# A change to a kernel

A Trainium2 kernel in Tile. Each change is traced through the code before it is run; then its result is given, and at the end why.

## The reference

~~~python
import jax, jax.numpy as jnp
from jax import lax
import numpy as np
D_MODEL = 2048
BATCH = 1
SEQ = 512
DEPTH = 1
PLE_DIM = 256
MIX_WIDTH = D_MODEL
HG_KEY = 128
HG_VAL = 128
HG_WIDTH = MIX_WIDTH // 2
HG_HEADS = HG_WIDTH // HG_KEY
ATT_HEAD_DIM = 128
ATT_WIDTH = MIX_WIDTH - HG_WIDTH
ATT_HEADS = ATT_WIDTH // ATT_HEAD_DIM
DILATED_BRANCHES = ((128, 1), (512, 4), (2048, 16))
ATT_BLOCK = 128
CHUNK = 64
D_FF = 5632
CONV_WIDTH = 3
EPS = 1e-6
IN_SIZES = (HG_WIDTH, HG_WIDTH, HG_WIDTH, HG_WIDTH, ATT_WIDTH, ATT_WIDTH, ATT_WIDTH)
IN_COLS = sum(IN_SIZES)
kernel_name = 'hymba_style_hgrn2_dilated_attn_trunk'
def rms_norm(x, w):
    x32 = x.astype(jnp.float32)
    y = x32 * lax.rsqrt(jnp.mean(x32 * x32, axis=-1, keepdims=True) + EPS)
    return (y * w.astype(jnp.float32)).astype(x.dtype)
def hgrn2_mixer(q_raw, f_raw, i_raw, g_raw, lb, norm_w):
    B, S, _ = q_raw.shape
    f32 = jnp.float32
    q = jax.nn.silu(q_raw.astype(f32)).reshape(B, S, HG_HEADS, HG_KEY)
    lbh = lb.astype(f32).reshape(HG_HEADS, HG_KEY)
    f = lbh + (1.0 - lbh) * jax.nn.sigmoid(f_raw.astype(f32).reshape(B, S, HG_HEADS, HG_KEY))
    k = 1.0 - f
    logf = jnp.log(f)
    v = i_raw.astype(f32).reshape(B, S, HG_HEADS, HG_VAL)
    n_chunks = S // CHUNK
    def to_chunks(t):
        return t.reshape(B, n_chunks, CHUNK, HG_HEADS, t.shape[-1]).transpose(1, 0, 3, 2, 4)
    qc, kc, vc = to_chunks(q), to_chunks(k), to_chunks(v)
    bc = jnp.cumsum(to_chunks(logf), axis=3)
    causal = jnp.tril(jnp.ones((CHUNK, CHUNK), dtype=bool))
    def step(state, xs):
        qt, kt, vt, bt = xs
        inter = jnp.einsum('bhck,bhkv->bhcv', qt * jnp.exp(bt), state)
        rel = bt[:, :, :, None, :] - bt[:, :, None, :, :]
        decay = jnp.exp(jnp.where(causal[:, :, None], rel, -jnp.inf))
        scores = jnp.einsum('bhtk,bhsk,bhtsk->bhts', qt, kt, decay)
        intra = jnp.einsum('bhts,bhsv->bhtv', scores, vt)
        b_last = bt[:, :, -1, :]
        new_state = jnp.exp(b_last)[..., None] * state + jnp.einsum(
            'bhsk,bhsv->bhkv', kt * jnp.exp(b_last[:, :, None, :] - bt), vt)
        return new_state, inter + intra
    s0 = jnp.zeros((B, HG_HEADS, HG_KEY, HG_VAL), f32)
    _, oc = lax.scan(step, s0, (qc, kc, vc, bc))
    o = oc.transpose(1, 0, 3, 2, 4).reshape(B, S, HG_HEADS, HG_VAL)
    o = o * lax.rsqrt(jnp.mean(o * o, axis=-1, keepdims=True) + EPS)
    o = o.reshape(B, S, HG_WIDTH) * norm_w.astype(f32) * jax.nn.silu(g_raw.astype(f32))
    return o.astype(q_raw.dtype)
def dilated_branch(q, k, v, window, dilation):
    B, Sp, H, E = q.shape
    span = window // dilation
    nb = Sp // dilation // ATT_BLOCK
    def to_blocks(t):
        return t.reshape(B, nb, ATT_BLOCK, dilation, H, E).transpose(0, 3, 4, 1, 2, 5)
    def with_prev(t):
        prev = jnp.pad(t[:, :, :, :-1], ((0, 0), (0, 0), (0, 0), (1, 0), (0, 0), (0, 0)))
        return jnp.concatenate([prev, t], axis=4)
    qb = to_blocks(q)
    kw, vw = with_prev(to_blocks(k)), with_prev(to_blocks(v))
    s = jnp.einsum('brhnqe,brhnke->brhnqk', qb, kw) * (E ** -0.5)
    qi = jnp.arange(ATT_BLOCK)[:, None]
    kj = jnp.arange(2 * ATT_BLOCK)[None, :]
    dist = ATT_BLOCK + qi - kj
    blk = jnp.arange(nb)[:, None, None]
    valid = (dist >= 0) & (dist <= span) & ((blk > 0) | (kj >= ATT_BLOCK)[None])
    s = jnp.where(valid, s, -jnp.inf)
    lse = jax.nn.logsumexp(s, axis=-1)
    o = jnp.einsum('brhnqk,brhnke->brhnqe', jnp.exp(s - lse[..., None]), vw)
    o = o.transpose(0, 3, 4, 1, 2, 5).reshape(B, Sp, H, E)
    lse = lse.transpose(0, 3, 4, 1, 2).reshape(B, Sp, H)
    return o, lse
def dilated_attention_mixer(q_raw, k_raw, v_raw):
    B, S, _ = q_raw.shape
    unit = ATT_BLOCK * max(d for _, d in DILATED_BRANCHES)
    Sp = -(-S // unit) * unit
    def prep(t):
        t = t.astype(jnp.float32).reshape(B, S, ATT_HEADS, ATT_HEAD_DIM)
        return jnp.pad(t, ((0, 0), (0, Sp - S), (0, 0), (0, 0)))
    q, k, v = prep(q_raw), prep(k_raw), prep(v_raw)
    branches = [dilated_branch(q, k, v, w, d) for w, d in DILATED_BRANCHES]
    outs = jnp.stack([o for o, _ in branches])
    lses = jnp.stack([l for _, l in branches])
    wts = jax.nn.softmax(lses, axis=0)
    o = jnp.einsum('nbsh,nbshe->bshe', wts, outs)[:, :S]
    return o.reshape(B, S, ATT_WIDTH).astype(q_raw.dtype)
def conv_gated_mlp(u, w_up, conv_w, conv_b, w_down):
    S = u.shape[1]
    up = u @ w_up
    pad = jnp.pad(up, ((0, 0), (CONV_WIDTH - 1, 0), (0, 0)))
    up = conv_b + sum(pad[:, j:j + S] * conv_w[j] for j in range(CONV_WIDTH))
    gate, val = jnp.split(up, 2, axis=-1)
    return (jax.nn.gelu(gate, approximate=True) * val) @ w_down
def setup_inputs(seed: int = 0) -> dict:
    key = jax.random.key(seed)
    ks = jax.random.split(key, 20)
    f32 = jnp.float32
    def nrm(k, shape, scale):
        return jax.random.normal(k, shape, f32) * scale
    def gain(k, shape):
        return 1.0 + 0.05 * jax.random.normal(k, shape, f32)
    L = DEPTH
    return {
        'x': nrm(ks[0], (BATCH, SEQ, D_MODEL), 1.0),
        'p': nrm(ks[1], (DEPTH, BATCH, SEQ, PLE_DIM), 1.0),
        'ln_mix_pre': gain(ks[2], (L, D_MODEL)),
        'w_in': nrm(ks[3], (L, D_MODEL, IN_COLS), D_MODEL ** -0.5),
        'lb_logits': nrm(ks[4], (L, HG_WIDTH), 0.1),
        'hgrn_norm': gain(ks[5], (L, HG_WIDTH)),
        'w_out': nrm(ks[6], (L, MIX_WIDTH, D_MODEL), MIX_WIDTH ** -0.5),
        'ln_mix_post': gain(ks[7], (L, D_MODEL)),
        'ln_ffn_pre': gain(ks[8], (L, D_MODEL)),
        'w_up': nrm(ks[9], (L, D_MODEL, 2 * D_FF), D_MODEL ** -0.5),
        'conv_w': nrm(ks[10], (L, CONV_WIDTH, 2 * D_FF), CONV_WIDTH ** -0.5),
        'conv_b': nrm(ks[11], (L, 2 * D_FF), 0.02),
        'w_down': nrm(ks[12], (L, D_FF, D_MODEL), D_FF ** -0.5),
        'ln_ffn_post': gain(ks[13], (L, D_MODEL)),
        'w_pe': nrm(ks[14], (L, PLE_DIM, D_MODEL), PLE_DIM ** -0.5),
        'w_pg': nrm(ks[15], (L, D_MODEL, D_MODEL), D_MODEL ** -0.5),
    }
def reference(x, p, ln_mix_pre, w_in, lb_logits, hgrn_norm, w_out, ln_mix_post,
              ln_ffn_pre, w_up, conv_w, conv_b, w_down, ln_ffn_post, w_pe, w_pg):
    lb_all = jnp.cumsum(jax.nn.softmax(lb_logits.astype(jnp.float32), axis=0), axis=0)
    lb_all = lb_all - lb_all[0]
    split_at = [int(c) for c in np.cumsum(IN_SIZES)[:-1]]
    h = x
    for l in range(DEPTH):
        u = rms_norm(h, ln_mix_pre[l])
        hq, hf, hi, hg, aq, ak, av = jnp.split(u @ w_in[l], split_at, axis=-1)
        o_rec = hgrn2_mixer(hq, hf, hi, hg, lb_all[l], hgrn_norm[l])
        o_att = dilated_attention_mixer(aq, ak, av)
        mixed = jnp.concatenate([o_rec, o_att], axis=-1) @ w_out[l]
        h = h + rms_norm(mixed, ln_mix_post[l])
        y = conv_gated_mlp(rms_norm(h, ln_ffn_pre[l]), w_up[l], conv_w[l], conv_b[l], w_down[l])
        h = h + rms_norm(y, ln_ffn_post[l])
        h = h + (p[l] @ w_pe[l]) * jax.nn.sigmoid(h @ w_pg[l])
    return h
_drawn_inputs = setup_inputs
def setup_inputs(seed=0):
    import zlib
    import numpy as np
    out = dict(_drawn_inputs(seed))
    spreads = {}
    factors = {'conv_b': 3.571}
    for name, (base, spread) in spreads.items():
        noise = np.random.default_rng([zlib.crc32(name.encode()), seed]).standard_normal(out[name].shape)
        drawn = base * np.exp(spread * noise) if base else spread * noise
        out[name] = __import__('jax').numpy.asarray(drawn.astype(out[name].dtype))
    for name, factor in factors.items():
        out[name] = (out[name] * factor).astype(out[name].dtype)
    return out
~~~

## The kernel

This version passes the check below. Parts that the changes do not touch are left out, as marked.

~~~python
from contextlib import ExitStack
import numpy as np
import concourse.bass as bass
import concourse.tile as tile
from concourse import mybir
from concourse.masks import make_identity
from concourse._compat import with_exitstack
F32 = mybir.dt.float32
F32R = mybir.dt.float32r
BF16 = mybir.dt.bfloat16
I32 = mybir.dt.int32
AF = mybir.ActivationFunctionType
ALU = mybir.AluOpType
PSUM = bass.MemoryType.PSUM
P = 128
S = 512
D = 2048
TT = S // P
KB = D // P
DFF = 5632
NFB = DFF // P
HG = 8
AH = 8
CH = 64
EPS = 1e-6
SCALE = P ** -0.5
# ... lines 27 to 46 left out
    return np.stack(out, axis=1).astype(np.int32)
@with_exitstack
def trunk(ctx, tc, x, p, ln_mix_pre, w_in, lb_logits, hgrn_norm, w_out, ln_mix_post,
# ... lines 50 to 54 left out
    const = ctx.enter_context(tc.tile_pool(name="const", bufs=1))
    rawp = ctx.enter_context(tc.tile_pool(name="rawp", bufs=2))
    splitp = ctx.enter_context(tc.tile_pool(name="splitp", bufs=4))
    slots = ctx.enter_context(tc.tile_pool(name="slots", bufs=1))
    mix_dram = tc.dram_tile([HG + AH, P, S], F32, name="mix_dram")
    h_dram = tc.dram_tile([S, D], F32, name="h_dram")
    ident = const.tile([P, P], F32, name="ident")
    make_identity(nc, ident)
    neg_half = const.tile([P, TT], F32, name="neg_half")
    nc.gpsimd.memset(neg_half, -0.5)
    def power(dst, ss, n, count):
        nc.gpsimd.tensor_scalar(ss, ss, 1.0 / count, EPS, op0=ALU.mult, op1=ALU.add)
# ... lines 67 to 75 stand in the diff
            lo = splitp.tile([P, step, ncol], F32R, tag="lo", name=f"lo_{name}_{k0}")
            with tc.high_priority(PRI_W):
# ... lines 78 to 85 stand in the diff
                for b in range(nblk):
# ... lines 87 to 96 stand in the diff
        for u in range(nkb // unit):
            for k0, step, hi, lo in weight_unit(w, r0 + u * unit * P, c0, unit, S, f"{name}_{u}"):
                for t, cols in enumerate(toks):
                    for i in range(step):
                        kb = u * unit + k0 + i
                        ah, al = act(kb)
                        nc.tensor.matmul(ps[t], ah[:, cols], hi[:, i, :], start=kb == 0, stop=False)
                        nc.tensor.matmul(ps[t], ah[:, cols], lo[:, i, :], start=False, stop=False)
                        nc.tensor.matmul(ps[t], al[:, cols], hi[:, i, :], start=False, stop=kb == nkb - 1)
        return ps
    def slot_view(tiles, per):
        return lambda kb: (tiles[kb // per][:, kb % per, 0, :], tiles[kb // per][:, kb % per, 1, :])
    full = [slice(t * P, (t + 1) * P) for t in range(TT)]
    half = [slice(0, P), slice(P, 2 * P)]
# ... lines 111 to 120 stand in the diff
    oml_c = const.tile([P, HG], F32, name="oml_c")
    norm_c = const.tile([P, HG], F32, name="norm_c")
    zeros = const.tile([P, S], BF16, name="zeros")
    nc.gpsimd.memset(zeros, 0.0)
    ones = const.tile([P, 1], F32, name="ones")
    nc.gpsimd.memset(ones, 1.0)
    with tc.tile_pool(name="pre", bufs=2) as pre:
        ln_b = pre.tile([P, D], F32, bufs=1, name="ln_b")
# ... lines 129 to 155 stand in the diff
        nc.vector.tensor_copy(lg, hps[:, :HG])
        dl = pre.tile([P, HG], F32, bufs=1, name="dl")
        nc.vector.tensor_tensor(dl, lg, lg, op=ALU.subtract)
        nc.scalar.activation(dl, dl, AF.Exp)
        inv = pre.tile([P, HG], F32, bufs=1, name="inv")
        nc.vector.reciprocal(inv, dl)
        nc.vector.tensor_tensor(dl, dl, inv, op=ALU.mult)
        nc.vector.tensor_tensor(lb_c, dl, dl, op=ALU.subtract)
# ... lines 164 to 178 stand in the diff
        nc.gpsimd.memset(reset.rearrange("p (c k) -> p c k", k=CH)[:, :, 0:1], 0.0)
# ... lines 180 to 186 stand in the diff
                with tc.high_priority(PRI_E):
                    nc.scalar.copy(v.rearrange("p a b -> p (a b)"), ps[t])
# ... lines 189 to 195 stand in the diff
                with tc.high_priority(PRI_E):
                    sg = hg.tile([P, S], F32, tag="sg", bufs=3, name=f"qs{pr}_{j}")
                    nc.scalar.activation(sg, ps[j], AF.Sigmoid)
                    nc.vector.tensor_tensor(q, ps[j], sg, op=ALU.mult)
# ... lines 200 to 206 stand in the diff
                g = hg.tile([P, S], F32, tag="g", bufs=3, name=f"g{pr}_{j}")
                with tc.high_priority(PRI_E):
                    sg = hg.tile([P, S], F32, tag="sg", bufs=3, name=f"gs{pr}_{j}")
                    nc.scalar.activation(sg, ps[j], AF.Sigmoid)
                    nc.vector.scalar_tensor_tensor(g, ps[j], norm_c[:, hh : hh + 1], sg, op0=ALU.mult, op1=ALU.mult)
# ... lines 212 to 218 stand in the diff
                k = hg.tile([P, S], F32, tag="k", bufs=3, name=f"k{pr}_{j}")
                b = hg.tile([P, S], F32, tag="b", bufs=3, name=f"b{pr}_{j}")
                with tc.high_priority(PRI_E):
                    f = hg.tile([P, S], F32, tag="sg", bufs=3, name=f"fs{pr}_{j}")
                    nc.scalar.activation(f, ps[j], AF.Sigmoid)
                    nc.vector.tensor_scalar(f, f, oml_c[:, hh : hh + 1], lb_c[:, hh : hh + 1], op0=ALU.mult, op1=ALU.add)
# ... lines 225 to 230 left out
        def mix(hh, q, k, b, g, vs):
            n = f"m{hh}"
            hl = hh % 4
            chunks = lambda ap: ap.rearrange("p (c k) -> p c k", k=CH)
# ... lines 235 to 241 stand in the diff
            diag = sc[:, 0:13:4, :]
            dsb = hg.tile([P, TT], F32, tag="dsb", name=f"{n}_dsb")
            nc.vector.tensor_copy(dsb, dps[:, :TT])
            nc.vector.tensor_tensor(
                diag, ident.unsqueeze(1).to_broadcast([P, TT, P]), dsb.unsqueeze(2).to_broadcast([P, TT, P]), op=ALU.mult
            )
            for li, h in enumerate(LEVELS):
                d = hg.tile([P, 2, S], F32, tag="d", bufs=2, name=f"{n}_d{h}")
                if h == 2:
# ... lines 251 to 253 left out
                    dk = d[:, 1, :].rearrange("p (a e) -> p a e", e=4)
                    nc.vector.tensor_tensor(dq, bv, ref, op=ALU.subtract)
                    nc.vector.tensor_scalar(d[:, 1, :], d[:, 0, :], -1.0, None, op0=ALU.mult)
# ... lines 257 to 263 stand in the diff
                        diag, lmask[:, li, :].unsqueeze(1).to_broadcast([P, TT, P]), sps
                    )
                    continue
# ... lines 267 to 270 left out
                zl, zr = sp(z)[:, :, 0, :], sp(z)[:, :, 1, :]
                nc.vector.tensor_tensor(zl, ref, bl, op=ALU.subtract)
                nc.vector.tensor_tensor(zr, br, ref, op=ALU.subtract)
# ... lines 274 to 280 stand in the diff
                        start=True, stop=True,
                    )
                nc.vector.copy_predicated(
# ... lines 284 to 292 left out
            nc.vector.tensor_tensor(
                chunks(e[:, 1, :]), bc[:, :, CH - 1 : CH].to_broadcast([P, S // CH, CH]), bc, op=ALU.subtract
            )
            nc.scalar.activation(e[:, 0, :], b, AF.Exp)
            nc.scalar.activation(e[:, 1, :], e[:, 1, :], AF.Exp)
            nc.scalar.activation(ec, bc[:, :, CH - 1], AF.Exp)
# ... lines 299 to 305 stand in the diff
                    ke[:, t * P : t * P + CH], qe[:, t * P + CH : (t + 1) * P], start=True, stop=True,
                )
            nc.vector.tensor_copy(diag[0:CH, :, CH:P], xps[0:CH, 0:2, :].rearrange("p a (b c) -> p (a b) c", c=CH))
            odd = lambda ap: ap.rearrange("p (a e k) -> p a e k", e=2, k=CH)[:, :, 1, :]
            even = lambda ap: ap.rearrange("p (a e k) -> p a e k", e=2, k=CH)[:, :, 0, :]
            ecv = ec.rearrange("p (a e) -> p a e", e=2)
            nc.vector.tensor_tensor(odd(qe), odd(qe), ecv[:, :, 0:1].to_broadcast([P, TT, CH]), op=ALU.mult)
            nc.vector.tensor_tensor(even(ke), even(ke), ecv[:, :, 1:2].to_broadcast([P, TT, CH]), op=ALU.mult)
            nc.tensor.matmul(xps[:, 2, :], ke[:, full[0]], qe[:, full[1]], start=True, stop=True)
            nc.tensor.matmul(xps[:, 3, :], ke[:, full[2]], qe[:, full[3]], start=True, stop=True)
# ... lines 316 to 327 stand in the diff
                    nc.tensor.matmul(
                        ops[:, t, :], sc[:, 4 * s + t - s, :], vs[s][:, hl, :],
                        start=False, stop=s == t, skip_group_check=True,
                    )
            ss = hg.tile([P, TT], F32, tag="ss", name=f"{n}_ss")
            rs = hg.tile([P, TT], F32, tag="rs", name=f"{n}_rs")
            on = hg.tile([P, TT, P], F32, tag="on", bufs=2, name=f"{n}_on")
            for t in range(TT):
                nc.scalar.activation(on[:, t, :], ops[:, t, :], AF.Square, accum_out=ss[:, t : t + 1])
# ... lines 337 to 365 stand in the diff
                with tc.high_priority(PRI_E):
# ... lines 367 to 453 stand in the diff
                t = th * 2 + j
                st = wo.tile([P, 8], F32, tag="st", bufs=4, name=f"st{th}_{j}")
                nc.vector.tensor_reduce(st[:, 0:1], sq[j][:, 0:4], axis=mybir.AxisListType.X, op=ALU.add)
                power(st[:, 1:2], st[:, 0:1], 1, D)
# ... lines 458 to 465 left out
                nc.vector.tensor_reduce(st[:, 2:3], sq[j][:, 4:8], axis=mybir.AxisListType.X, op=ALU.add)
                power(st[:, 3:4], st[:, 2:3], 1, D)
                for n in range(4):
                    nn = slice(n * 512, (n + 1) * 512)
                    u2 = wo.tile([P, S], F32, tag="u2", name=f"u2{t}_{n}")
# ... lines 471 to 477 stand in the diff
    u2_act = slot_view(u2T, 4)
# ... lines 479 to 487 stand in the diff
            col = lambda j: conv_c[:, j, c : c + 1]
            nc.scalar.activation(t, ps, AF.Identity, bias=col(3), scale=col(2))
# ... lines 490 to 497 stand in the diff
                    t = conv(ps[j], pr * 2 + j, f"cg{pr}_{j}")
                    g = ml.tile([P, S], F32, tag="gate", bufs=4, name=f"gate{pr}_{j}")
                    nc.scalar.activation(g, t, AF.Gelu_apprx_tanh)
# ... lines 501 to 507 stand in the diff
            for j in range(2):
                with tc.high_priority(PRI_E):
                    t = conv(ps[j], NFB + pr * 2 + j, f"cv{pr}_{j}")
                    nc.vector.tensor_tensor(t, t, gates[j], op=ALU.mult)
                    b = (pr % 2) * 2 + j
                    split_to(gT[g][:, b, 0, :], gT[g][:, b, 1, :], t)
        def accumulate(ps, t, n, g):
            nn = slice(n * 512, (n + 1) * 512)
            with tc.high_priority(PRI_E):
                if g == 0:
                    nc.scalar.copy(yacc[:, t, nn], ps)
                else:
                    nc.vector.tensor_tensor(yacc[:, t, nn], yacc[:, t, nn], ps, op=ALU.add)
# ... lines 521 to 562 stand in the diff
                junk = fin.tile([P, S], F32, tag="junk", bufs=1, name=f"fj{t}_{n}")
                nc.scalar.activation(junk, yacc[:, t, nn], AF.Square, accum_out=st[:, n : n + 1])
            nc.vector.tensor_reduce(st[:, 4:5], st[:, 0:4], axis=mybir.AxisListType.X, op=ALU.add)
            power(st[:, 5:6], st[:, 4:5], 1, D)
            for n in range(4):
                nn = slice(n * 512, (n + 1) * 512)
                hp = fin.tile([P, S], F32, tag="hp", name=f"hp{t}_{n}")
# ... lines 570 to 590 stand in the diff
                        sg = fin.tile([P, S], F32, tag="sg", name=f"sg{t}_{n}")
                        nc.scalar.activation(sg, pg[j], AF.Sigmoid)
                        nc.vector.tensor_tensor(sg, sg, pe[j], op=ALU.mult)
                        nc.vector.tensor_tensor(sg, sg, yacc[:, t, nn], op=ALU.add)
# ... lines 595 to 599 left out
def kernel(**inputs):
# ... lines 601 to 605 left out
    for name in _INS + list(consts):
        a = np.ascontiguousarray(inputs[name] if name in inputs else consts[name])
        arrays[f"in_{name}"] = a
        args.append(nc.dram_tensor(f"in_{name}", a.shape, mybir.dt.from_np(a.dtype), kind="ExternalInput").ap())
    args.append(nc.dram_tensor("out_0", (1, S, D), F32, kind="ExternalOutput").ap())
# ... lines 611 to 614 left out
~~~

## The check

Each version is built for the chip and then run in the instruction-level simulator with its race detector on. The run must end, and the outputs must be finite and agree with the reference within bounds. A version can fail by a data race, a semaphore race, a deadlock, NaN or inf, wrong values, a read of memory that it has not written, or a refusal by the build. The simulator fills memory that was never written with NaN and refuses most reads of bytes that still belong to an earlier tile. Tile gives a tile its slot at its first write; tiles of one tag take their slots in the order in which the code first writes them, while other ready work may be reordered; a deadlock over slots is found when the kernel is built. The race detector takes semaphore waits and drains, with what follows from them, as order. Queue order serves between TensorE's matmuls and transposes, except in the row-tile case below; on another engine it does not order a compute instruction's write after an earlier compute instruction's read, whatever the distance. It also counts as data races, when nothing orders them, two engines on one PSUM bank and 32-partition quadrant, reads included; two matmuls from different row tiles of one tiling mode into one bank and quadrant; and two Pool instructions in which different Q7 cores both read or both write the same 16 partitions, the cores being counted from each operand's start partition. A wait on an engine's compute instruction covers its earlier compute instructions. Most reads of SBUF or PSUM bytes last written under another tensor's name are refused, padding included.

## Change 1, to the kernel above

~~~diff
--- before.py
+++ after.py
@@ -67,9 +67,15 @@
         nc.gpsimd.tensor_tensor(dst, ss, neg_half[:, :n], op=ALU.pow)
     def act_slot(tag, name, tokens=S):
         return slots.tile([P, D // tokens, 2, tokens], F32R, tag=tag, name=name)
-    def weight_unit(w, r0, c0, nk, ncol, name):
+    loaded = {}
+    def load_unit(w, r0, c0, nk, ncol, name):
         raw = rawp.tile([P, nk, ncol], F32, tag="raw", name=f"raw_{name}")
         nc.sync.dma_start(raw, w[r0 : r0 + nk * P, c0 : c0 + ncol].rearrange("(k p) n -> p k n", p=P))
+        loaded[name] = raw
+    def weight_unit(w, r0, c0, nk, ncol, name):
+        if name not in loaded:
+            load_unit(w, r0, c0, nk, ncol, name)
+        raw = loaded.pop(name)
         step = max(1, nk // 2)
         for k0 in range(0, nk, step):
             hi = splitp.tile([P, step, ncol], F32R, tag="hi", name=f"hi_{name}_{k0}")
@@ -78,8 +84,9 @@
                 nc.scalar.copy(hi, raw[:, k0 : k0 + step, :])
                 nc.vector.tensor_tensor(lo, raw[:, k0 : k0 + step, :], hi.bitcast(F32), op=ALU.subtract)
             yield k0, step, hi, lo
-    def project_cols(w, c0, nblk, act, pool, name):
-        ps = [pool.tile([P, S], F32, tag="acc", name=f"ps_{name}_{b}") for b in range(nblk)]
+    def project_cols(w, c0, nblk, act, pool, name, tok=slice(0, S), ps=None):
+        if ps is None:
+            ps = [pool.tile([P, S], F32, tag="acc", name=f"ps_{name}_{b}") for b in range(nblk)]
         nk = 16 // nblk
         for u in range(KB // nk):
             for k0, step, hi, lo in weight_unit(w, u * nk * P, c0, nk, nblk * P, f"{name}_{u}"):
@@ -87,10 +94,11 @@
                     cols = slice(b * P, (b + 1) * P)
                     for i in range(step):
                         kb = u * nk + k0 + i
-                        ah, al = act(kb)
-                        nc.tensor.matmul(ps[b], hi[:, i, cols], ah, start=kb == 0, stop=False)
-                        nc.tensor.matmul(ps[b], hi[:, i, cols], al, start=False, stop=False)
-                        nc.tensor.matmul(ps[b], lo[:, i, cols], ah, start=False, stop=kb == KB - 1)
+                        ah, al = (a[:, tok] for a in act(kb))
+                        o = ps[b][:, tok]
+                        nc.tensor.matmul(o, hi[:, i, cols], ah, start=kb == 0, stop=False)
+                        nc.tensor.matmul(o, hi[:, i, cols], al, start=False, stop=False)
+                        nc.tensor.matmul(o, lo[:, i, cols], ah, start=False, stop=kb == KB - 1)
         return ps
     def project_rows(w, r0, c0, nkb, act, toks, pool, name, tag="acc", unit=4):
         ps = [pool.tile([P, S], F32, tag=tag, name=f"ps_{name}_{t}") for t in range(len(toks))]
@@ -111,10 +119,11 @@
     def split_to(hi_out, lo_out, src):
         nc.scalar.copy(hi_out, src)
         nc.vector.tensor_tensor(lo_out, src, hi_out.bitcast(F32), op=ALU.subtract)
+    C_Q, C_F, C_I, C_G = 0, 1024, 2048, 3072
+    C_AQ, C_AK, C_AV = 4096, 5120, 6144
     uT = [act_slot(f"A{i}", f"uT{i}") for i in range(4)]
-    mixer = ctx.enter_context(ExitStack())
-    acc1 = mixer.enter_context(tc.tile_pool(name="acc1", bufs=4, space=PSUM))
-    aux1 = mixer.enter_context(tc.tile_pool(name="aux1", bufs=4, space=PSUM))
+    acc = ctx.enter_context(tc.tile_pool(name="acc", bufs=4, space=PSUM))
+    aux = ctx.enter_context(tc.tile_pool(name="aux", bufs=4, space=PSUM))
     cols_c = const.tile([P, 4 * 2 * NFB], F32, name="cols_c")
     conv_c = cols_c.rearrange("p (j c) -> p j c", j=4)
     lb_c = const.tile([P, HG], F32, name="lb_c")
@@ -129,27 +138,50 @@
         xts = []
         for t in range(TT):
             xt = pre.tile([P, D], F32, tag="xt", bufs=4, name=f"xt{t}")
-            nc.sync.dma_start(xt, x[0, t * P : (t + 1) * P, :])
+            for c in range(0, D, D if t else S):
+                w = D if t else S
+                nc.sync.dma_start(xt[:, c : c + w], x[0, t * P : (t + 1) * P, c : c + w])
             xts.append(xt)
             if t == 0:
                 nc.sync.dma_start(ln_b, ln_mix_pre[0:1, :].partition_broadcast(P))
+            if t < 2:
+                load_unit(w_in[0], t * S, C_I, 4, S, f"hi0_{t}")
         for t in range(TT):
             xs = pre.tile([P, D], F32, tag="xs", name=f"xs{t}")
             ss = pre.tile([P, 1], F32, tag="ss", name=f"ss{t}")
             rs = pre.tile([P, 1], F32, tag="rs", name=f"rs{t}")
-            nc.scalar.activation(xs, xts[t], AF.Square, accum_out=ss)
+            if t == 0:
+                s4 = pre.tile([P, 4], F32, bufs=1, name="s4")
+                for g in range(4):
+                    gg = slice(g * S, (g + 1) * S)
+                    nc.scalar.activation(xs[:, gg], xts[t][:, gg], AF.Square, accum_out=s4[:, g : g + 1])
+                nc.vector.tensor_reduce(ss, s4, axis=mybir.AxisListType.X, op=ALU.add)
+            else:
+                nc.scalar.activation(xs, xts[t], AF.Square, accum_out=ss)
+            ahead = 3 if t else 0
+            xl = [None] * 4
+            for g in range(ahead):
+                gg = slice(g * S, (g + 1) * S)
+                xl[g] = pre.tile([P, S], F32, tag="xl", bufs=6, name=f"xl{t}_{g}")
+                nc.gpsimd.tensor_tensor(xl[g], xts[t][:, gg], ln_b[:, gg], op=ALU.mult)
             power(rs, ss, 1, D)
-            nc.vector.scalar_tensor_tensor(xs, xts[t], rs[:, 0:1], ln_b, op0=ALU.mult, op1=ALU.mult)
             for g in range(4):
-                ps = aux1.tile([P, 4, P], F32, tag="aux", name=f"xtr{t}_{g}")
+                gg = slice(g * S, (g + 1) * S)
+                if g < ahead:
+                    nc.vector.tensor_scalar(xs[:, gg], xl[g], rs[:, 0:1], None, op0=ALU.mult)
+                else:
+                    nc.vector.scalar_tensor_tensor(
+                        xs[:, gg], xts[t][:, gg], rs[:, 0:1], ln_b[:, gg], op0=ALU.mult, op1=ALU.mult
+                    )
+                ps = aux.tile([P, 4, P], F32, tag="aux", name=f"xtr{t}_{g}")
                 for i in range(4):
                     kb = g * 4 + i
                     nc.tensor.transpose(ps[:, i, :], xs[:, kb * P : (kb + 1) * P], ident)
                 split_to(uT[g][:, :, 0, full[t]], uT[g][:, :, 1, full[t]], ps)
         hrow = pre.tile([2 * HG, P], F32, bufs=1, name="hrow")
-        nc.sync.dma_start(hrow[0:HG, :], lb_logits.rearrange("a (h k) -> (a h) k", k=P))
-        nc.sync.dma_start(hrow[HG : 2 * HG, :], hgrn_norm.rearrange("a (h k) -> (a h) k", k=P))
-        hps = aux1.tile([P, S], F32, tag="aux", name="hps")
+        nc.gpsimd.dma_start(hrow[0:HG, :], lb_logits.rearrange("a (h k) -> (a h) k", k=P))
+        nc.gpsimd.dma_start(hrow[HG : 2 * HG, :], hgrn_norm.rearrange("a (h k) -> (a h) k", k=P))
+        hps = aux.tile([P, S], F32, tag="aux", name="hps")
         nc.tensor.transpose(hps[:, : 2 * HG], hrow, ident[: 2 * HG, : 2 * HG])
         nc.vector.tensor_copy(norm_c, hps[:, HG : 2 * HG])
         lg = pre.tile([P, HG], F32, bufs=1, name="lg")
@@ -164,15 +196,13 @@
         nc.vector.tensor_scalar(oml_c, lb_c, -1.0, 1.0, op0=ALU.mult, op1=ALU.add)
         crow = pre.tile([2 * NFB, 4, P], F32, bufs=1, name="crow")
         for j in range(3):
-            nc.sync.dma_start(crow[:, j, :], conv_w[0, j, :].rearrange("(c k) -> c k", k=P))
-        nc.sync.dma_start(crow[:, 3, :], conv_b[0, :].rearrange("(c k) -> c k", k=P))
-        cps = aux1.tile([P, 4, 2 * NFB], F32, tag="aux", name="cps")
+            nc.gpsimd.dma_start(crow[:, j, :], conv_w[0, j, :].rearrange("(c k) -> c k", k=P))
+        nc.gpsimd.dma_start(crow[:, 3, :], conv_b[0, :].rearrange("(c k) -> c k", k=P))
+        cps = aux.tile([P, 4, 2 * NFB], F32, tag="aux", name="cps")
         for j in range(4):
             nc.tensor.transpose(cps[:, j, :], crow[:, j, :], ident[: 2 * NFB, : 2 * NFB])
         nc.vector.tensor_copy(conv_c, cps)
     u_act = slot_view(uT, 4)
-    C_Q, C_F, C_I, C_G = 0, 1024, 2048, 3072
-    C_AQ, C_AK, C_AV = 4096, 5120, 6144
     with tc.tile_pool(name="hg", bufs=2) as hg:
         reset = hg.tile([P, S], F32, bufs=1, name="reset")
         nc.gpsimd.memset(reset, 1.0)
@@ -180,7 +210,7 @@
         lmask = hg.tile([P, len(LEVELS), P], I32, bufs=1, name="lmask")
         nc.sync.dma_start(lmask, c_level)
         def evac_v(grp):
-            ps = project_rows(w_in[0], 0, C_I + grp * 512, KB, u_act, full, acc1, f"hi{grp}")
+            ps = project_rows(w_in[0], 0, C_I + grp * 512, KB, u_act, full, acc, f"hi{grp}")
             vs = []
             for t in range(TT):
                 v = hg.tile([P, 4, P], F32, tag="v", bufs=8, name=f"hv{grp}_{t}")
@@ -189,7 +219,7 @@
                 vs.append(v)
             return vs
         def evac_q(pr):
-            ps = project_cols(w_in[0], C_Q + pr * 256, 2, u_act, acc1, f"hq{pr}")
+            ps = project_cols(w_in[0], C_Q + pr * 256, 2, u_act, acc, f"hq{pr}")
             res = []
             for j in range(2):
                 q = hg.tile([P, S], F32, tag="q", bufs=3, name=f"q{pr}_{j}")
@@ -200,7 +230,7 @@
                 res.append(q)
             return res
         def evac_g(pr):
-            ps = project_cols(w_in[0], C_G + pr * 256, 2, u_act, acc1, f"hg{pr}")
+            ps = project_cols(w_in[0], C_G + pr * 256, 2, u_act, acc, f"hg{pr}")
             res = []
             for j in range(2):
                 hh = pr * 2 + j
@@ -212,7 +242,7 @@
                 res.append(g)
             return res
         def evac_f(pr):
-            ps = project_cols(w_in[0], C_F + pr * 256, 2, u_act, acc1, f"hf{pr}")
+            ps = project_cols(w_in[0], C_F + pr * 256, 2, u_act, acc, f"hf{pr}")
             res = []
             for j in range(2):
                 hh = pr * 2 + j
@@ -235,7 +265,7 @@
             tiles = lambda ap: ap.rearrange("p (a t) -> p a t", t=P)
             qk = hg.tile([P, S], F32, tag="qk", bufs=1, name=f"{n}_qk")
             nc.gpsimd.tensor_tensor(qk, q, k, op=ALU.mult)
-            dps = aux1.tile([P, S], F32, tag="aux", name=f"{n}_dps")
+            dps = aux.tile([P, S], F32, tag="aux", name=f"{n}_dps")
             for t in range(TT):
                 nc.tensor.matmul(dps[:, t : t + 1], qk[:, full[t]], ones, start=True, stop=True)
             sc = hg.tile([P, 13, P], F32, tag="sc", bufs=2, name=f"{n}_sc")
@@ -257,7 +287,7 @@
                     nc.scalar.activation(d, d, AF.Exp)
                     nc.vector.tensor_tensor(d[:, 0, :], d[:, 0, :], q, op=ALU.mult)
                     nc.vector.tensor_tensor(d[:, 1, :], d[:, 1, :], k, op=ALU.mult)
-                    sps = aux1.tile([P, TT, P], F32, tag="aux", name=f"{n}_s{h}")
+                    sps = aux.tile([P, TT, P], F32, tag="aux", name=f"{n}_s{h}")
                     for t in range(TT):
                         nc.tensor.matmul(sps[:, t, :], d[:, 1, full[t]], d[:, 0, full[t]], start=True, stop=True)
                     nc.vector.copy_predicated(
@@ -274,7 +304,7 @@
                 nc.scalar.activation(z, z, AF.Exp)
                 nc.vector.tensor_tensor(zl, zl, sp(k)[:, :, 0, :], op=ALU.mult)
                 nc.vector.tensor_tensor(zr, zr, sp(q)[:, :, 1, :], op=ALU.mult)
-                sps = aux1.tile([P, TT, CH], F32, tag="aux", name=f"{n}_s{h}")
+                sps = aux.tile([P, TT, CH], F32, tag="aux", name=f"{n}_s{h}")
                 for t in range(TT):
                     nc.tensor.matmul(
                         sps[:, t, :].rearrange("p (a h) -> p a h", h=h), z[:, full[t]], sp(z[:, full[t]])[:, :, 1, :],
@@ -299,7 +329,7 @@
             qe, ke = e[:, 0, :], e[:, 1, :]
             nc.vector.tensor_tensor(qe, qe, q, op=ALU.mult)
             nc.vector.tensor_tensor(ke, ke, k, op=ALU.mult)
-            xps = aux1.tile([P, TT, P], F32, tag="aux", name=f"{n}_x")
+            xps = aux.tile([P, TT, P], F32, tag="aux", name=f"{n}_x")
             for t in range(TT):
                 nc.tensor.matmul(
                     xps[0:CH, t // 2, (t % 2) * CH : (t % 2 + 1) * CH],
@@ -316,12 +346,13 @@
             nc.scalar.copy(sc[:, 1:10:8, :], xps[:, 2:4, :])
             nc.vector.tensor_scalar(ke[:, full[0]], ke[:, full[0]], ec[:, 2:3], ec[:, 3:4], op0=ALU.mult, op1=ALU.mult)
             nc.vector.tensor_scalar(qe[:, full[3]], qe[:, full[3]], ec[:, 4:5], ec[:, 5:6], op0=ALU.mult, op1=ALU.mult)
-            yps = aux1.tile([P, TT, P], F32, tag="aux", name=f"{n}_y")
+            yps = aux.tile([P, TT, P], F32, tag="aux", name=f"{n}_y")
             nc.tensor.matmul(yps[:, 0:2, :], ke[:, full[0]], qe[:, 2 * P : 4 * P], start=True, stop=True)
             nc.tensor.matmul(yps[:, 2:4, :], ke[:, full[1]], qe[:, 2 * P : 4 * P], start=True, stop=True)
             nc.scalar.copy(sc[:, 2:4, :], yps[:, 0:2, :])
             nc.scalar.copy(sc[:, 5:7, :], yps[:, 2:4, :])
-            ops = aux1.tile([P, TT, P], F32, tag="aux", name=f"{n}_o")
+            flush()
+            ops = aux.tile([P, TT, P], F32, tag="aux", name=f"{n}_o")
             nc.tensor.matmul(ops.rearrange("p a b -> p (a b)"), zeros[:, :P], zeros, start=True, stop=True)
             for t in range(TT):
                 for s in range(t + 1):
@@ -337,29 +368,40 @@
             power(rs, ss, TT, P)
             for t in range(TT):
                 nc.vector.tensor_scalar(on[:, t, :], ops[:, t, :], rs[:, t : t + 1], None, op0=ALU.mult)
-            tps = aux1.tile([P, TT, P], F32, tag="aux", name=f"{n}_t")
+            pending.append((hh, on, g))
+        def flush():
+            if not pending:
+                return
+            hh, on, g = pending.pop()
+            n = f"m{hh}"
+            tps = aux.tile([P, TT, P], F32, tag="aux", name=f"{n}_t")
             for t in range(TT):
                 nc.tensor.transpose(tps[:, t, :], on[:, t, :], ident)
             og = hg.tile([P, S], F32, tag="og", bufs=2, name=f"{n}_og")
             nc.vector.tensor_tensor(og, tps.rearrange("p a b -> p (a b)"), g, op=ALU.mult)
             nc.gpsimd.dma_start(mix_dram[hh], og)
         vs = None
+        pending = []
         for pr in range(HG // 2):
             if pr % 2 == 0:
                 vs = evac_v(pr // 2)
+                flush()
             qs = evac_q(pr)
+            flush()
             fs = evac_f(pr)
             gs = evac_g(pr)
             for j in range(2):
                 mix(pr * 2 + j, qs[j], fs[j][0], fs[j][1], gs[j], vs)
+        flush()
     slots_b = ctx.enter_context(tc.tile_pool(name="slots_b", bufs=1))
     def b_slot(i, name, tokens=S):
         return slots_b.tile([P, D // tokens, 2, tokens], F32R, tag=f"B{i}", name=name)
+    mst = ctx.enter_context(tc.tile_pool(name="mst", bufs=2))
     with tc.tile_pool(name="at", bufs=2) as at:
         dmask = at.tile([P, S], F32, bufs=1, name="dmask")
         nc.sync.dma_start(dmask, c_dist)
         def evac_plain(c0, nm, tag):
-            ps = project_cols(w_in[0], c0, 2, u_act, acc1, nm)
+            ps = project_cols(w_in[0], c0, 2, u_act, acc, nm)
             res = []
             for j in range(2):
                 r = at.tile([P, S], F32, tag=tag, bufs=3, name=f"{nm}_{j}")
@@ -367,87 +409,98 @@
                     nc.scalar.copy(r, ps[j])
                 res.append(r)
             return res
-        def attend(ah, q, k, vs):
-            n = f"a{ah}"
-            hl = ah % 4
-            pT = at.tile([P, TT, S], F32, tag="pT", bufs=1, name=f"{n}_pT")
+        def attend(heads, qs, ks, vs, direct):
+            pTs = [at.tile([P, 13, P], F32, tag="pT", bufs=2, name=f"a{h}_pT") for h in heads]
             for t in range(TT):
                 w = (t + 1) * P
-                sps = aux1.tile([P, S], F32, tag="aux", name=f"{n}_s{t}")
-                nc.tensor.matmul(sps[:, :w], q[:, full[t]], k[:, :w], start=True, stop=True)
-                sm = at.tile([P, S], F32, tag="sm", name=f"{n}_sm{t}")
-                st = at.tile([P, 4], F32, tag="st", bufs=4, name=f"{n}_st{t}")
-                nc.vector.tensor_tensor_reduce(
-                    out=sm[:, :w], in0=sps[:, :w], in1=dmask[:, S - w :], scale=1.0, scalar=-3e38,
-                    op0=ALU.add, op1=ALU.max, accum_out=st[:, 0:1],
-                )
-                nc.vector.tensor_scalar(st[:, 1:2], st[:, 0:1], -SCALE, None, op0=ALU.mult)
-                nc.scalar.activation(sm[:, :w], sm[:, :w], AF.Exp, bias=st[:, 1:2], scale=SCALE, accum_out=st[:, 2:3])
-                nc.vector.reciprocal(st[:, 3:4], st[:, 2:3])
-                nc.vector.tensor_scalar(sm[:, :w], sm[:, :w], st[:, 3:4], None, op0=ALU.mult)
-                tps = aux1.tile([P, TT, P], F32, tag="aux", name=f"{n}_t{t}")
-                for s in range(t + 1):
-                    nc.tensor.transpose(tps[:, s, :], sm[:, full[s]], ident)
-                nc.vector.tensor_copy(pT[:, : t + 1, full[t]], tps[:, : t + 1, :])
-            ops = aux1.tile([P, S], F32, tag="aux", name=f"{n}_o")
-            for s in range(TT):
-                nc.tensor.matmul(
-                    ops[:, s * P :], vs[s][:, hl, :], pT[:, s, s * P :], start=s == 0, stop=s == TT - 1,
-                    skip_group_check=True,
-                )
-            og = at.tile([P, S], F32, tag="og", name=f"{n}_og")
-            nc.scalar.copy(og, ops)
-            nc.gpsimd.dma_start(mix_dram[HG + ah], og)
+                for h, q, k, pT in zip(heads, qs, ks, pTs):
+                    n = f"a{h}"
+                    sps = aux.tile([P, S], F32, tag="aux", name=f"{n}_s{t}")
+                    nc.tensor.matmul(sps[:, :w], q[:, full[t]], k[:, :w], start=True, stop=True)
+                    sm = at.tile([P, S], F32, tag="sm", bufs=4, name=f"{n}_sm{t}")
+                    st = at.tile([P, 4], F32, tag="st", bufs=8, name=f"{n}_st{t}")
+                    nc.vector.tensor_tensor_reduce(
+                        out=sm[:, :w], in0=sps[:, :w], in1=dmask[:, S - w :], scale=1.0, scalar=-3e38,
+                        op0=ALU.add, op1=ALU.max, accum_out=st[:, 0:1],
+                    )
+                    nc.vector.tensor_scalar(st[:, 1:2], st[:, 0:1], -SCALE, None, op0=ALU.mult)
+                    nc.scalar.activation(
+                        sm[:, :w], sm[:, :w], AF.Exp, bias=st[:, 1:2], scale=SCALE, accum_out=st[:, 2:3]
+                    )
+                    nc.vector.reciprocal(st[:, 3:4], st[:, 2:3])
+                    nc.vector.tensor_scalar(sm[:, :w], sm[:, :w], st[:, 3:4], None, op0=ALU.mult)
+                    tps = aux.tile([P, TT, P], F32, tag="aux", name=f"{n}_t{t}")
+                    for s in range(t + 1):
+                        nc.tensor.transpose(tps[:, s, :], sm[:, full[s]], ident)
+                    nc.vector.tensor_copy(pT[:, t : 4 * t + 1 : 3, :], tps[:, : t + 1, :])
+            for h, pT in zip(heads, pTs):
+                n = f"a{h}"
+                ops = aux.tile([P, S], F32, tag="aux", name=f"{n}_o")
+                for s in range(TT):
+                    nc.tensor.matmul(
+                        ops[:, s * P :], vs[s][:, h % 4, :], pT[:, 4 * s : 3 * s + 4, :], start=s == 0,
+                        stop=s == TT - 1, skip_group_check=True,
+                    )
+                if direct:
+                    for th in range(2):
+                        d = mixT[th][1][:, HG - AH + h, :, :]
+                        split_to(d[:, 0, :], d[:, 1, :], ops[:, th * 256 : (th + 1) * 256])
+                else:
+                    og = at.tile([P, S], F32, tag="og", bufs=1, name=f"{n}_og")
+                    nc.scalar.copy(og, ops)
+                    nc.gpsimd.dma_start(mix_dram[HG + h], og)
+        mixT = [[b_slot(i, f"mT0_{i}", 256) for i in range(2)], None]
         vs = None
         for pr in range(AH // 2):
             if pr % 2 == 0:
-                ps = project_rows(w_in[0], 0, C_AV + (pr // 2) * 512, KB, u_act, full, acc1, f"av{pr}")
+                ps = project_rows(w_in[0], 0, C_AV + (pr // 2) * 512, KB, u_act, full, acc, f"av{pr}")
                 vs = []
                 for t in range(TT):
-                    v = at.tile([P, 4, P], F32, tag="v", bufs=6, name=f"av{pr}_{t}")
+                    v = at.tile([P, 4, P], F32, tag="v", bufs=5, name=f"av{pr}_{t}")
                     with tc.high_priority(PRI_E):
                         nc.scalar.copy(v.rearrange("p a b -> p (a b)"), ps[t])
                     vs.append(v)
             qs = evac_plain(C_AQ + pr * 256, f"aq{pr}", "q")
             ks = evac_plain(C_AK + pr * 256, f"ak{pr}", "k")
-            for j in range(2):
-                attend(pr * 2 + j, qs[j], ks[j], vs)
-    mixer.close()
-    with tc.tile_pool(name="wo", bufs=2) as wo, tc.tile_pool(name="acc2", bufs=6, space=PSUM) as acc2, tc.tile_pool(
-        name="aux2", bufs=2, space=PSUM
-    ) as aux2:
+            last = pr == AH // 2 - 1
+            if last:
+                mixT[1] = [act_slot(f"A{i}", f"mT1_{i}", 256) for i in range(2)]
+            attend([pr * 2, pr * 2 + 1], qs, ks, vs, last)
+    with tc.tile_pool(name="wo", bufs=2) as wo:
         lnp_b = wo.tile([P, D], F32, bufs=1, name="lnp_b")
         nc.sync.dma_start(lnp_b, ln_mix_post[0:1, :].partition_broadcast(P))
         lnf_b = wo.tile([P, D], F32, bufs=1, name="lnf_b")
         nc.sync.dma_start(lnf_b, ln_ffn_pre[0:1, :].partition_broadcast(P))
         def load_mix(th, tiles):
-            for c in range(4):
-                st = wo.tile([P, 4, 2 * P], F32, tag="mst", name=f"mst{th}_{c}")
+            for c in range(7):
+                st = mst.tile([P, 2, 2 * P], F32, tag="mst", name=f"mst{th}_{c}")
                 nc.sync.dma_start(
-                    st, mix_dram[c * 4 : (c + 1) * 4, :, th * 256 : (th + 1) * 256].rearrange("h p t -> p h t")
+                    st, mix_dram[c * 2 : (c + 1) * 2, :, th * 256 : (th + 1) * 256].rearrange("h p t -> p h t")
                 )
-                d = tiles[c // 2]
-                r = slice((c % 2) * 4, (c % 2) * 4 + 4)
+                d = tiles[c // 4]
+                r = slice((c % 4) * 2, (c % 4) * 2 + 2)
                 split_to(d[:, r, 0, :], d[:, r, 1, :], st)
-        mixT = [
-            [b_slot(i, f"mT0_{i}", 256) for i in range(2)],
-            [act_slot(f"A{i}", f"mT1_{i}", 256) for i in range(2)],
-        ]
         load_mix(0, mixT[0])
         load_mix(1, mixT[1])
         u2T = []
+        early = {}
         for th in range(2):
             m_act = slot_view(mixT[th], 8)
             y = [wo.tile([P, D], F32, tag="y", name=f"y{th}_{j}") for j in range(2)]
             sq = [wo.tile([P, 8], F32, tag="sq", bufs=4, name=f"sq{th}_{j}") for j in range(2)]
             for n in range(4):
                 nn = slice(n * 512, (n + 1) * 512)
-                ps = project_rows(w_out[0], 0, n * 512, KB, m_act, half, acc2, f"wo{th}_{n}")
+                ps = project_rows(w_out[0], 0, n * 512, KB, m_act, half, acc, f"wo{th}_{n}")
                 for j in range(2):
                     with tc.high_priority(PRI_E):
                         junk = wo.tile([P, S], F32, tag="junk", bufs=1, name=f"jk{th}_{n}_{j}")
                         nc.scalar.activation(junk, ps[j], AF.Square, accum_out=sq[j][:, n : n + 1])
                         nc.vector.tensor_tensor(y[j][:, nn], ps[j], lnp_b[:, nn], op=ALU.mult)
+            if th == 1:
+                for c0 in (0, DFF):
+                    early[c0] = project_cols(
+                        w_up[0], c0, 2, slot_view(u2T, 4), acc, f"ue{c0}", tok=slice(0, 2 * P)
+                    )
             if th == 0:
                 u2T = [act_slot("A2", "u2T0"), act_slot("A3", "u2T1"), b_slot(0, "u2T2"), b_slot(1, "u2T3")]
             for j in range(2):
@@ -471,7 +524,7 @@
                     nc.vector.scalar_tensor_tensor(
                         u2, y[j][:, nn], st[:, 3:4], lnf_b[:, nn], op0=ALU.mult, op1=ALU.mult
                     )
-                    ps = aux2.tile([P, 4, P], F32, tag="aux", name=f"u2t{t}_{n}")
+                    ps = aux.tile([P, 4, P], F32, tag="aux", name=f"u2t{t}_{n}")
                     for i in range(4):
                         nc.tensor.transpose(ps[:, i, :], u2[:, full[i]], ident)
                     split_to(u2T[n][:, :, 0, full[t]], u2T[n][:, :, 1, full[t]], ps)
@@ -479,9 +532,7 @@
     ytail = ctx.enter_context(tc.tile_pool(name="ytail", bufs=1))
     yacc = ytail.tile([P, TT, D], F32, name="yacc")
     NG = NFB // 4
-    with tc.tile_pool(name="ml", bufs=3) as ml, tc.tile_pool(name="acc3", bufs=4, space=PSUM) as acc3, tc.tile_pool(
-        name="acc4", bufs=4, space=PSUM
-    ) as acc4:
+    with tc.tile_pool(name="ml", bufs=3) as ml:
         gT = {}
         def conv(ps, c, nm):
             t = ml.tile([P, S], F32, tag="cv", bufs=4, name=nm)
@@ -490,8 +541,12 @@
             nc.vector.scalar_tensor_tensor(t[:, 1:], ps[:, : S - 1], col(1), t[:, 1:], op0=ALU.mult, op1=ALU.add)
             nc.vector.scalar_tensor_tensor(t[:, 2:], ps[:, : S - 2], col(0), t[:, 2:], op0=ALU.mult, op1=ALU.add)
             return t
+        def up(c0, pr, name):
+            if pr:
+                return project_cols(w_up[0], c0 + pr * 256, 2, u2_act, acc, name)
+            return project_cols(w_up[0], c0, 2, u2_act, acc, name, tok=slice(2 * P, S), ps=early[c0])
         def up_gate(pr):
-            ps = project_cols(w_up[0], pr * 256, 2, u2_act, acc3, f"ug{pr}")
+            ps = up(0, pr, f"ug{pr}")
             gates = []
             for j in range(2):
                 with tc.high_priority(PRI_E):
@@ -501,7 +556,7 @@
                 gates.append(g)
             return gates
         def up_val(pr, gates):
-            ps = project_cols(w_up[0], DFF + pr * 256, 2, u2_act, acc3, f"uv{pr}")
+            ps = up(DFF, pr, f"uv{pr}")
             g = pr // 2
             if pr % 2 == 0:
                 gT[g] = act_slot(f"A{g % 2}", f"gT{g}")
@@ -521,42 +576,28 @@
         def down(g):
             for n in range(4):
                 ps = project_rows(
-                    w_down[0], g * 512, n * 512, 4, slot_view([gT[g]], 4), full, acc4, f"dn{g}_{n}"
+                    w_down[0], g * 512, n * 512, 4, slot_view([gT[g]], 4), full, aux, f"dn{g}_{n}", tag="aux"
                 )
                 for t in range(TT):
                     accumulate(ps[t], t, n, g)
         for pr in range(NFB // 2):
             gates = up_gate(pr)
-            if pr % 2 == 0 and pr >= 2:
+            if pr % 2 == 0 and 2 <= pr < NFB // 2 - 2:
                 down(pr // 2 - 1)
             up_val(pr, gates)
         for th in range(2):
-            for n in range(4):
-                ps = project_rows(
-                    w_down[0], (NG - 1) * 512, n * 512, 4, slot_view([gT[NG - 1]], 4),
-                    full[th * 2 : th * 2 + 2], acc4, f"dl{th}_{n}",
-                )
-                for j in range(2):
-                    accumulate(ps[j], th * 2 + j, n, NG - 1)
-    with tc.tile_pool(name="fin", bufs=2) as fin, tc.tile_pool(name="accg", bufs=4, space=PSUM) as accg, tc.tile_pool(
-        name="acce", bufs=2, space=PSUM
-    ) as acce, tc.tile_pool(name="aux5", bufs=2, space=PSUM) as aux5:
+            for g in (NG - 2, NG - 1):
+                for n in range(4):
+                    ps = project_rows(
+                        w_down[0], g * 512, n * 512, 4, slot_view([gT[g]], 4),
+                        full[th * 2 : th * 2 + 2], aux, f"dl{th}_{g}_{n}", tag="aux",
+                    )
+                    for j in range(2):
+                        accumulate(ps[j], th * 2 + j, n, g)
+    with tc.tile_pool(name="fin", bufs=2) as fin:
         lno_b = fin.tile([P, D], F32, bufs=1, name="lno_b")
         nc.sync.dma_start(lno_b, ln_ffn_post[0:1, :].partition_broadcast(P))
-        pT = act_slot("A1", "pT")
-        for t in range(TT):
-            pt = fin.tile([P, 256], F32, tag="pt", name=f"pt{t}")
-            nc.sync.dma_start(pt, p[0, 0, t * P : (t + 1) * P, :])
-            ps = aux5.tile([P, 4, P], F32, tag="aux", name=f"ptr{t}")
-            for i in range(2):
-                nc.tensor.transpose(ps[:, i, :], pt[:, full[i]], ident)
-            split_to(pT[:, 0:2, 0, full[t]], pT[:, 0:2, 1, full[t]], ps[:, 0:2, :])
-        p_act = slot_view([pT], 4)
-        h2T = [
-            [act_slot("A2", "h2T0_0", 256), act_slot("A3", "h2T0_1", 256)],
-            [b_slot(0, "h2T1_0", 256), b_slot(1, "h2T1_1", 256)],
-        ]
-        for t in range(TT):
+        def finish(t):
             st = fin.tile([P, 8], F32, tag="st", name=f"fst{t}")
             for n in range(4):
                 nn = slice(n * 512, (n + 1) * 512)
@@ -570,21 +611,38 @@
                 nc.sync.dma_start(hp, h_dram[t * P : (t + 1) * P, nn])
                 yv = yacc[:, t, nn]
                 nc.vector.scalar_tensor_tensor(yv, yv, st[:, 5:6], lno_b[:, nn], op0=ALU.mult, op1=ALU.mult)
-                nc.vector.tensor_tensor(yv, yv, hp, op=ALU.add)
-                ps = aux5.tile([P, 4, P], F32, tag="aux", name=f"h2t{t}_{n}")
+                nc.gpsimd.tensor_tensor(yv, yv, hp, op=ALU.add)
+                ps = aux.tile([P, 4, P], F32, tag="aux", name=f"h2t{t}_{n}")
                 for i in range(4):
                     nc.tensor.transpose(ps[:, i, :], yacc[:, t, n * 512 + i * P : n * 512 + (i + 1) * P], ident)
                 d = h2T[t // 2][n // 2]
                 r = slice((n % 2) * 4, (n % 2) * 4 + 4)
                 split_to(d[:, r, 0, half[t % 2]], d[:, r, 1, half[t % 2]], ps)
+        h2T = [
+            [act_slot("A2", "h2T0_0", 256), act_slot("A3", "h2T0_1", 256)],
+            [b_slot(0, "h2T1_0", 256), b_slot(1, "h2T1_1", 256)],
+        ]
+        finish(0)
+        finish(1)
+        pT = act_slot("A1", "pT")
+        for t in range(TT):
+            pt = fin.tile([P, 256], F32, tag="pt", name=f"pt{t}")
+            nc.sync.dma_start(pt, p[0, 0, t * P : (t + 1) * P, :])
+            ps = aux.tile([P, 4, P], F32, tag="aux", name=f"ptr{t}")
+            for i in range(2):
+                nc.tensor.transpose(ps[:, i, :], pt[:, full[i]], ident)
+            split_to(pT[:, 0:2, 0, full[t]], pT[:, 0:2, 1, full[t]], ps[:, 0:2, :])
+        p_act = slot_view([pT], 4)
         for th in range(2):
             h_act = slot_view(h2T[th], 8)
             for n in range(4):
+                if th == 0 and n in (1, 2):
+                    finish(n + 1)
                 nn = slice(n * 512, (n + 1) * 512)
+                pg = project_rows(w_pg[0], 0, n * 512, KB, h_act, half, acc, f"pg{th}_{n}")
                 pe = project_rows(
-                    w_pe[0], 0, n * 512, 2, p_act, full[th * 2 : th * 2 + 2], acce, f"pe{th}_{n}", tag="pe", unit=2
+                    w_pe[0], 0, n * 512, 2, p_act, full[th * 2 : th * 2 + 2], aux, f"pe{th}_{n}", tag="aux", unit=2
                 )
-                pg = project_rows(w_pg[0], 0, n * 512, KB, h_act, half, accg, f"pg{th}_{n}")
                 for j in range(2):
                     t = th * 2 + j
                     with tc.high_priority(PRI_E):
~~~

### Trace

1. The diff, hunk by hunk.
 - `load_unit`/`loaded`: splits the weight DMA (tag `raw`, 2 slots) from its use.
 - `project_cols`: gains `tok` and `ps`.
 - PSUM: one `acc` (4 banks) and one `aux` (4 banks) for the whole kernel.
 - Prologue: `xt0` loads in quarters, two units prefetch, `s4`, `xl` (6 slots) on Pool, small loads move to the gpsimd queue.
 - `mix`: the tail is deferred into `flush` through `pending`.
 - `mst` pool moves outward.
 - `attend`: two heads, packed `pT` [P,13,P], last pair written straight into `mixT`.
 - `load_mix`: 7 trips of two heads.
 - `early`: first 256 tokens of two `w_up` blocks; `up` does the rest.
 - Down projection: groups 9 and 10 deferred, on `aux`.
 - Final part: `finish(t)` interleaved, one add moved to Pool.

2. Prefetch: does the stored tile match its consumer? `load_unit(w_in[0], t * S, C_I, 4, S, f"hi0_{t}")` gives rows 0 and 512, names `hi0_0`, `hi0_1`. `evac_v(0)` asks for `f"{name}_{u}"` with name `hi0`, row `u * 4 * 128`, column `C_I`, nk 4, ncol 512: identical. Both `raw` slots fill; `hi0_2` waits for the splits of `hi0_0`. No other weight unit is named before these. `C_I` is now defined above its use.

3. Prologue writes. For t=0, c = 0, 512, 1024, 1536 with w=512 cover `xt0`; for others one trip of 2048. `s4` gets all four columns before `tensor_reduce` into `ss`. `xl[g]` = x·ln on Pool, SBUF only, then times `rs` into `xs`: the same product. Every `xs` quarter is rewritten before its transposes, and Tile orders the overwrite after Square. `xl` slots: t=1 takes 3, t=2 takes 3, t=3 needs those of t=1, freed by DVE after `power` of t=1, which stands earlier in the code. No cycle.

4. PSUM count: 4 + 4 banks of 2 KiB is all 8. `cps` is 4·88·4 = 1408 bytes and fits. Every shape under `aux` stays within one bank.

5. `flush`: can a slot be held by work that sits after its requester? Head 0 appends (on, g). `mix(1)` calls `flush()` before its `ops` and before its own `on`. Head 1 stays pending into pr=1, and is flushed after `evac_q(1)`, ahead of `evac_g(1)`, so `g` (3 slots) frees in code order. After pr=3 a last `flush()` writes head 7. All eight `mix_dram` rows are stored once, with `hh` from the popped tuple.

6. Packed `pT`: does each read find written blocks? Writes `t : 4t+1 : 3`: t=0 {0}; t=1 {1,4}; t=2 {2,5,8}; t=3 {3,6,9,12}, so block is t+3s. Reads `4s : 3s+4`: s=0 {0..3}; s=1 {4,5,6}; s=2 {8,9}; s=3 {12}. Unwritten 7, 10, 11 are not read. Sizes 512, 384, 256, 128 match `ops[:, s*P:]`. The operand is a plain [partition, n, 128] free pattern. The s=0 matmul starts the whole bank, so later ones accumulate.

7. Direct heads. `HG - AH + h` is h, so heads 6, 7 land at rows 6, 7 of tile 1, which are kb 14, 15. `load_mix` covers c=0..6: c//4 gives tile 0 rows 0..7 and tile 1 rows 0..5. Together all 16 rows; rows 14, 15 of `mix_dram` are neither written nor read. `mT1_1` takes tag A1 from `uT1`, whose last readers are the ak3 matmuls, earlier in the code and needed by the same attention. B slots are free then.

8. `early`: are the activations there? It runs in th=1, reading tokens 0..255 of `u2T`, written in th=0 for t=0,1 in all four tiles. B0/B1 pass from `mT0` after th=0's projections. Its four accumulators fill `acc` until `up` reads them; in between, the th=1 tail uses only `aux`, so nothing waits for a fifth bank. pr=0 frees two in `up_gate`, two in `up_val`, before pr=1 asks.

9. Does the second `start=kb == 0` spoil the first half? The Trainium skill's PSUM page states that `first_mm` clears bits over the whole 2 KiB bank and not data. Tokens 0..255 have had their last accumulation, so the clear is harmless if early matmuls come first. Could the halves interleave, having disjoint columns? Each call uses four `hi` tiles and `hi` has 4 slots: `ue0`, `ue5632`, `ug0`, `uv0` first-write in that order. A first `ug0` tile needs a `hi` slot that an earlier tile frees. TensorE work on the two halves also follows code order, since both write one PSUM tile's bank, with the later half waiting on th=1's `u2T`. So `ug0`'s matmuls cannot precede `ue0`'s. `uv0` against `ue5632` is the same with `ug0` between. TensorE queue order then lands the writes in order.

10. Down groups: pr=2..18 even calls `down(0..8)`; pr=20 skips; the tail does g=9 and 10 for each half. `gT[10]` takes A0 from `gT[8]`, consumed at pr=18; `gT[9]` keeps A1. All 11 groups are added once, g=0 by copy first.

11. Final part: `finish(0)`, `finish(1)` precede th=0's projections; `finish(2)`, `finish(3)` run at n=1, 2 and fill `h2T[1]` before th=1. `pT` takes A1 after `gT[9]`. `pe` holds two `aux` banks and `pg` two `acc` banks; both are produced before the sigmoid that frees them. The Pool add touches SBUF only, all starting at partition 0.

12. Space, fin part, bytes: const 3104, raw 16384, split 32768, A 65536, B 32768, mst 4096, yacc 32768 = 187424; fin 8192+64+2048+4096+2048+4096 = 20544. Total 207968 against about 208 KiB, about 4,900 free. The tail of the final loop is left out; no further tile is printed there. Attention: 154656 + 48384 = 203040. The wo phase shrinks by 4096, ml is near 203808, and the prologue is far below the limit.

13. Nothing found stays open. The riskiest access is the second `start` in the banks of `early`; it closes because `tok=slice(0, 2 * P)` groups have ended with `stop=kb == KB - 1` before it, and the clear leaves data alone. The SBUF margin in `fin` is the next concern. The forecast is a pass.

Verdict before the run: it passes the check (chance of passing: 86 in 100).

### Result

The version passed the check.

## Why change 1 passed

A near version produced NaN or inf:

~~~text
NonfiniteError: mix_dram_69 has 32768 nan elements, 50%
~~~

From that version to this one:

~~~diff
--- before.py
+++ after.py
@@ -393,4 +393,5 @@
             for j in range(2):
                 mix(pr * 2 + j, qs[j], fs[j][0], fs[j][1], gs[j], vs)
+        flush()
     slots_b = ctx.enter_context(tc.tile_pool(name="slots_b", bufs=1))
     def b_slot(i, name, tokens=S):
~~~

The easiest break is the deferred tail of `mix`. It now ends with `pending.append((hh, on, g))`, and the store `nc.gpsimd.dma_start(mix_dram[hh], og)` runs only inside `flush()`, which pops one head and otherwise returns. Each head is therefore stored by a later call: inside the next `mix`, or after `evac_v` or `evac_q` of the next pair. The last head, 7, has no next `mix` and no next pair, so only the `flush()` after the `pr` loop stores it.

The near version lacks exactly that line, so `mix_dram[7]` stays unwritten. `load_mix` then reads two heads at a time: for c=3 the slice is heads 6 and 7, 2·128·256 = 65536 elements, of which head 7 is 32768, or 50%. That matches "32768 nan elements, 50%". The message names no instruction; the th=0, c=3 load is the likely one.

The rule comes from the section on the check: memory never written holds NaN, and a version fails by NaN. The rest follows from the code: one append per head, at most one pop per call. With the line present, all eight recurrent heads are stored before the loads.

On a chip. No chip run of this version is shown, and a pass in the simulator leaves that open.

The trace in hindsight. Step 5 decided it: "After pr=3 a last `flush()` writes head 7" is the very line whose absence gives NaN, and its order of pops recounts correctly. One clause of step 11 is loose: the sigmoid reads and frees only the `pg` bank, and `nc.vector.tensor_tensor(sg, sg, pe[j], op=ALU.mult)` after it frees the `pe` bank, which changes nothing in the count of banks. Step 13 ranked the second `start` in the `early` banks as riskiest; the near run shows only the `flush` risk, and the pass settles the `early` case for the simulator alone. The sum in step 12 recounts to 207968, with about 4,900 left; it noted the left-out final lines, and the accepted build settles that space fits. Step 9's order of the two token halves rested on the one PSUM tile that both write and on code order, and the pass agrees.

To carry over. When a loop body's tail is deferred into a queue that the next trip empties, count pushes against pops and check that the last item is popped after the loop, before its output is read.
